# Windowed attention: emission order of the score matmuls for two heads packed into three PSUM banks, and their interleaving with the transposes on the Tensor Engine

A Trainium2 kernel in Tile, reviewed for correctness before it was run.

## The reference

~~~python
import jax
import jax.numpy as jnp
from jax import lax
import numpy as np
D_MODEL = 2048
BATCH = 1
SEQ = 512
DEPTH = 1
GRID_W = 64
CTX_LEN = 256
D_MIX = D_MODEL
D_ATTN = D_MIX // 2
D_RWKV = D_MIX - D_ATTN
HEAD_DIM = 64
N_HEADS_A = D_ATTN // HEAD_DIM
N_KV_HEADS = 4
GQA_GROUP = N_HEADS_A // N_KV_HEADS
WINDOW = 128
BLOCK = 128
BAND = BLOCK + 2 * WINDOW
ROPE_BASE = 10000.0
RWKV_HEAD = 64
N_HEADS_R = D_RWKV // RWKV_HEAD
D_DECAY_LORA = max(32, int(round(1.8 * D_RWKV ** 0.5 / 32)) * 32)
D_AAA_LORA = max(32, int(round(1.8 * D_RWKV ** 0.5 / 32)) * 32)
D_GATE_LORA = max(32, int(round(0.6 * D_RWKV ** 0.8 / 32)) * 32)
D_FF = -(-(8 * D_MODEL) // (3 * 256)) * 256
NORM_EPS = 1e-6
LNX_EPS = 64e-5
MASK_VALUE = -1e30
ATTN_SPLITS = (D_ATTN, N_KV_HEADS * HEAD_DIM, N_KV_HEADS * HEAD_DIM)
RWKV_SPLITS = (D_RWKV, D_RWKV, D_RWKV, D_DECAY_LORA, D_DECAY_LORA, D_AAA_LORA, D_AAA_LORA, D_GATE_LORA)
D_IN_ATTN = sum(ATTN_SPLITS)
D_IN_RWKV = sum(RWKV_SPLITS)
D_IN = D_IN_ATTN + D_IN_RWKV
F32 = jnp.float32
kernel_name = 'hybrid_swa_rwkv7_dit_block'
def _split(z, sizes):
    return jnp.split(z, [int(s) for s in np.cumsum(sizes)[:-1]], axis=-1)
def rmsnorm(x, g):
    xf = x.astype(F32)
    y = xf * lax.rsqrt(jnp.mean(xf * xf, axis=-1, keepdims=True) + NORM_EPS)
    return (y * g.astype(F32)).astype(x.dtype)
def modulate(h, shift, scale):
    return h * (1 + scale) + shift
def swiglu(h, w1, w3, w2):
    return (jax.nn.silu(h @ w1) * (h @ w3)) @ w2
def axial_rope(x, row, col):
    half = HEAD_DIM // 2
    nf = half // 2
    freqs = 1.0 / (ROPE_BASE ** (jnp.arange(nf, dtype=F32) / nf))
    def rot(xa, pos):
        ang = pos.astype(F32)[:, None] * freqs[None, :]
        cos = jnp.cos(ang)[None, :, None, :]
        sin = jnp.sin(ang)[None, :, None, :]
        x1, x2 = xa[..., :nf], xa[..., nf:]
        return jnp.concatenate([x1 * cos - x2 * sin, x2 * cos + x1 * sin], axis=-1)
    xf = x.astype(F32)
    return jnp.concatenate([rot(xf[..., :half], row), rot(xf[..., half:], col)], axis=-1).astype(x.dtype)
def sink_softmax(s, sink_hg):
    sk = sink_hg[None, :, :, None, None]
    m = jnp.maximum(jnp.max(s, axis=-1, keepdims=True), sk)
    p = jnp.exp(s - m)
    return p / (jnp.sum(p, axis=-1, keepdims=True) + jnp.exp(sk - m))
def windowed_gqa(q, k, v, k_ctx, v_ctx, sink):
    B, T = q.shape[0], q.shape[1]
    nb = T // BLOCK
    scale = HEAD_DIM ** -0.5
    qb = (q.astype(F32) * scale).reshape(B, nb, BLOCK, N_KV_HEADS, GQA_GROUP, HEAD_DIM)
    qb = qb.transpose(1, 0, 2, 3, 4, 5)
    pad = ((0, 0), (WINDOW, WINDOW), (0, 0), (0, 0))
    kp = jnp.pad(k.astype(F32), pad)
    vp = jnp.pad(v.astype(F32), pad)
    kc = k_ctx.astype(F32)
    vc = v_ctx.astype(F32)
    sink_hg = sink.astype(F32).reshape(N_KV_HEADS, GQA_GROUP)
    offs_q = jnp.arange(BLOCK)
    offs_k = jnp.arange(BAND) - WINDOW
    in_window = jnp.abs(offs_q[:, None] - offs_k[None, :]) <= WINDOW
    def one_block(args):
        qi, bi = args
        start = bi * BLOCK
        kb = lax.dynamic_slice_in_dim(kp, start, BAND, axis=1)
        vb = lax.dynamic_slice_in_dim(vp, start, BAND, axis=1)
        kpos = start + offs_k
        valid = in_window & ((kpos >= 0) & (kpos < T))[None, :]
        s_band = jnp.where(valid, jnp.einsum('bqhgd,bkhd->bhgqk', qi, kb), MASK_VALUE)
        s_ctx = jnp.einsum('bqhgd,bkhd->bhgqk', qi, kc)
        p = sink_softmax(jnp.concatenate([s_band, s_ctx], axis=-1), sink_hg)
        return jnp.einsum('bhgqk,bkhd->bqhgd', p, jnp.concatenate([vb, vc], axis=1))
    out = lax.map(one_block, (qb, jnp.arange(nb)))
    return out.transpose(1, 0, 2, 3, 4, 5).reshape(B, T, D_ATTN).astype(q.dtype)
def context_gqa(q, k, v, sink):
    B, C = q.shape[0], q.shape[1]
    qf = (q.astype(F32) * HEAD_DIM ** -0.5).reshape(B, C, N_KV_HEADS, GQA_GROUP, HEAD_DIM)
    s = jnp.einsum('bqhgd,bkhd->bhgqk', qf, k.astype(F32))
    p = sink_softmax(s, sink.astype(F32).reshape(N_KV_HEADS, GQA_GROUP))
    return jnp.einsum('bhgqk,bkhd->bqhgd', p, v.astype(F32)).reshape(B, C, D_ATTN).astype(q.dtype)
def token_shift(h, mu_prev, mu_next):
    prev = jnp.pad(h, ((0, 0), (1, 0), (0, 0)))[:, :-1]
    nxt = jnp.pad(h, ((0, 0), (0, 1), (0, 0)))[:, 1:]
    return h + mu_prev * (prev - h) + mu_next * (nxt - h)
def _heads(t):
    return t.reshape(t.shape[0], t.shape[1], N_HEADS_R, RWKV_HEAD)
def rwkv_prepare(z, mu_prev, mu_next, w0, w_up, a0, a_up, k_k, k_a, g_up):
    zs = token_shift(z.astype(F32), mu_prev, mu_next)
    r, k, v, wdf, wdb, adf, adb, gd = _split(zs, RWKV_SPLITS)
    kk = _heads(k * k_k)
    kk = kk * lax.rsqrt(jnp.maximum(jnp.sum(kk * kk, axis=-1, keepdims=True), 1e-12))
    dirs = []
    for d, (wd, ad) in enumerate(((wdf, adf), (wdb, adb))):
        wlog = -jax.nn.softplus(-(w0[d] + jnp.tanh(wd) @ w_up[d])) - 0.5
        decay = jnp.exp(-jnp.exp(wlog))
        a = jax.nn.sigmoid(a0[d] + ad @ a_up[d])
        kd = k * (1 + (a - 1) * k_a)
        dirs.append((_heads(decay), _heads(kd), _heads(a)))
    gate = jax.nn.sigmoid(gd) @ g_up
    return _heads(r), _heads(v), kk, dirs, gate
def wkv_scan(state0, r, w, k, v, kk, a, reverse):
    tm = lambda t: jnp.swapaxes(t, 0, 1)
    xs = (tm(r), tm(w), tm(k), tm(v), tm(-kk), tm(kk * a))
    def step(S, inp):
        r_t, w_t, k_t, v_t, nkk_t, b_t = inp
        sa = jnp.einsum('bhvk,bhk->bhv', S, nkk_t)
        S = S * w_t[:, :, None, :] + sa[..., None] * b_t[:, :, None, :] + v_t[..., None] * k_t[:, :, None, :]
        return S, jnp.einsum('bhvk,bhk->bhv', S, r_t)
    S_final, ys = lax.scan(step, state0, xs, reverse=reverse)
    return S_final, jnp.swapaxes(ys, 0, 1)
def rwkv_output(y, r, v, dirs, gate, r_k, lnx_g, lnx_b):
    B, T = y.shape[0], y.shape[1]
    mean = jnp.mean(y, axis=-1, keepdims=True)
    var = jnp.mean(jnp.square(y - mean), axis=-1, keepdims=True)
    yn = ((y - mean) * lax.rsqrt(var + LNX_EPS)).reshape(B, T, D_RWKV) * lnx_g + lnx_b
    rk = r_k.reshape(N_HEADS_R, RWKV_HEAD)
    bonus = sum(jnp.sum(r * kd * rk, axis=-1, keepdims=True) * v for _, kd, _ in dirs)
    return (yn + bonus.reshape(B, T, D_RWKV)) * gate
def hybrid_layer(x, xc, c, c_ctx, row, col, ada_w, ada_b, norm1_g, norm2_g, w_in, attn_sink,
                 ts_prev, ts_next, w0, w_up, a0, a_up, k_k, k_a, r_k, g_up, lnx_g, lnx_b,
                 w_out, ffn_w1, ffn_w3, ffn_w2, update_ctx):
    B, T = x.shape[0], x.shape[1]
    C = xc.shape[1]
    mod = jax.nn.silu(c) @ ada_w + ada_b
    mod_c = jax.nn.silu(c_ctx) @ ada_w + ada_b
    sh1, sc1, g1, sh2, sc2, g2 = jnp.split(mod[:, None, :], 6, axis=-1)
    sh1c, sc1c, g1c, sh2c, sc2c, g2c = jnp.split(mod_c, 6, axis=-1)
    z = modulate(rmsnorm(x, norm1_g), sh1, sc1) @ w_in
    zc = modulate(rmsnorm(xc, norm1_g), sh1c, sc1c) @ w_in
    za, zr = z[..., :D_IN_ATTN], z[..., D_IN_ATTN:]
    zca, zcr = zc[..., :D_IN_ATTN], zc[..., D_IN_ATTN:]
    q, k, v = _split(za, ATTN_SPLITS)
    q = axial_rope(q.reshape(B, T, N_HEADS_A, HEAD_DIM), row, col)
    k = axial_rope(k.reshape(B, T, N_KV_HEADS, HEAD_DIM), row, col)
    v = v.reshape(B, T, N_KV_HEADS, HEAD_DIM)
    qc, kc, vc = _split(zca, ATTN_SPLITS)
    kc = kc.reshape(B, C, N_KV_HEADS, HEAD_DIM)
    vc = vc.reshape(B, C, N_KV_HEADS, HEAD_DIM)
    attn = windowed_gqa(q, k, v, kc, vc, attn_sink)
    rw_args = (ts_prev, ts_next, w0, w_up, a0, a_up, k_k, k_a, g_up)
    r, vr, kk, dirs, gate = rwkv_prepare(zr, *rw_args)
    rc, vrc, kkc, dirsc, gatec = rwkv_prepare(zcr, *rw_args)
    S0 = jnp.zeros((B, N_HEADS_R, RWKV_HEAD, RWKV_HEAD), F32)
    y_lat = jnp.zeros_like(r)
    yc_dirs = []
    for d in range(2):
        rev = d == 1
        wd, kd, ad = dirs[d]
        wdc, kdc, adc = dirsc[d]
        Sc, yc_d = wkv_scan(S0, rc, wdc, kdc, vrc, kkc, adc, rev)
        _, y_d = wkv_scan(Sc, r, wd, kd, vr, kk, ad, rev)
        y_lat = y_lat + y_d
        yc_dirs.append(yc_d)
    rw = rwkv_output(y_lat, r, vr, dirs, gate, r_k, lnx_g, lnx_b).astype(x.dtype)
    x = x + g1 * (jnp.concatenate([attn, rw], axis=-1) @ w_out)
    x = x + g2 * swiglu(modulate(rmsnorm(x, norm2_g), sh2, sc2), ffn_w1, ffn_w3, ffn_w2)
    if update_ctx:
        attn_c = context_gqa(qc.reshape(B, C, N_HEADS_A, HEAD_DIM), kc, vc, attn_sink)
        rw_c = rwkv_output(yc_dirs[0] + yc_dirs[1], rc, vrc, dirsc, gatec, r_k, lnx_g, lnx_b).astype(xc.dtype)
        xc = xc + g1c * (jnp.concatenate([attn_c, rw_c], axis=-1) @ w_out)
        xc = xc + g2c * swiglu(modulate(rmsnorm(xc, norm2_g), sh2c, sc2c), ffn_w1, ffn_w3, ffn_w2)
    return x, xc
def setup_inputs(seed: int = 0) -> dict:
    key = jax.random.key(seed)
    ks = jax.random.split(key, 27)
    nrm = lambda k, shape, s: jax.random.normal(k, shape, jnp.float32) * s
    uni = lambda k, shape, lo, hi: jax.random.uniform(k, shape, jnp.float32, lo, hi)
    L = DEPTH
    return {
        'x': nrm(ks[0], (BATCH, SEQ, D_MODEL), 1.0),
        'c': nrm(ks[1], (BATCH, D_MODEL), 1.0),
        'ctx': nrm(ks[2], (BATCH, CTX_LEN, D_MODEL), 1.0),
        'c_ctx': nrm(ks[3], (D_MODEL,), 1.0),
        'ada_w': nrm(ks[4], (L, D_MODEL, 6 * D_MODEL), 0.5 * D_MODEL ** -0.5),
        'ada_b': nrm(ks[5], (L, 6 * D_MODEL), 0.02),
        'norm1_g': 1.0 + nrm(ks[6], (L, D_MODEL), 0.05),
        'norm2_g': 1.0 + nrm(ks[7], (L, D_MODEL), 0.05),
        'w_in': nrm(ks[8], (L, D_MODEL, D_IN), D_MODEL ** -0.5),
        'attn_sink': nrm(ks[9], (L, N_HEADS_A), 0.5),
        'ts_prev': uni(ks[10], (L, D_IN_RWKV), 0.0, 0.5),
        'ts_next': uni(ks[11], (L, D_IN_RWKV), 0.0, 0.5),
        'w0': uni(ks[12], (L, 2, D_RWKV), -4.0, 1.0),
        'w_up': nrm(ks[13], (L, 2, D_DECAY_LORA, D_RWKV), 0.1),
        'a0': nrm(ks[14], (L, 2, D_RWKV), 0.5),
        'a_up': nrm(ks[15], (L, 2, D_AAA_LORA, D_RWKV), 0.1),
        'k_k': 0.85 + nrm(ks[16], (L, D_RWKV), 0.05),
        'k_a': 1.0 + nrm(ks[17], (L, D_RWKV), 0.05),
        'r_k': nrm(ks[18], (L, D_RWKV), 0.1),
        'g_up': nrm(ks[19], (L, D_GATE_LORA, D_RWKV), D_GATE_LORA ** -0.5),
        'lnx_g': 1.0 + nrm(ks[20], (L, D_RWKV), 0.05),
        'lnx_b': nrm(ks[21], (L, D_RWKV), 0.02),
        'w_out': nrm(ks[22], (L, D_MIX, D_MODEL), D_MIX ** -0.5),
        'ffn_w1': nrm(ks[23], (L, D_MODEL, D_FF), D_MODEL ** -0.5),
        'ffn_w3': nrm(ks[24], (L, D_MODEL, D_FF), D_MODEL ** -0.5),
        'ffn_w2': nrm(ks[25], (L, D_FF, D_MODEL), D_FF ** -0.5),
        'final_norm_g': 1.0 + nrm(ks[26], (D_MODEL,), 0.05),
    }
def reference(x, c, ctx, c_ctx, ada_w, ada_b, norm1_g, norm2_g, w_in, attn_sink, ts_prev, ts_next,
              w0, w_up, a0, a_up, k_k, k_a, r_k, g_up, lnx_g, lnx_b, w_out, ffn_w1, ffn_w3, ffn_w2,
              final_norm_g):
    seq_len = x.shape[1]
    rows = seq_len // GRID_W
    row = jnp.repeat(jnp.arange(rows, dtype=jnp.int32), GRID_W)
    col = jnp.tile(jnp.arange(GRID_W, dtype=jnp.int32), rows)
    xc = ctx
    for i in range(DEPTH):
        x, xc = hybrid_layer(x, xc, c, c_ctx, row, col, ada_w[i], ada_b[i], norm1_g[i], norm2_g[i],
                             w_in[i], attn_sink[i], ts_prev[i], ts_next[i], w0[i], w_up[i], a0[i],
                             a_up[i], k_k[i], k_a[i], r_k[i], g_up[i], lnx_g[i], lnx_b[i], w_out[i],
                             ffn_w1[i], ffn_w3[i], ffn_w2[i], update_ctx=(i < DEPTH - 1))
    return rmsnorm(x, final_norm_g)
_drawn_inputs = setup_inputs
def setup_inputs(seed=0):
    import zlib
    import numpy as np
    out = dict(_drawn_inputs(seed))
    spreads = {}
    factors = {'ada_b': 2.687,
     'norm1_g': 4.976,
     'norm2_g': 15.475,
     'attn_sink': 8.0,
     'w_up': 3.761,
     'k_k': 200.0,
     'k_a': 5.019,
     'lnx_g': 64.0,
     'lnx_b': 200.0}
    for name, (base, spread) in spreads.items():
        noise = np.random.default_rng([zlib.crc32(name.encode()), seed]).standard_normal(out[name].shape)
        drawn = base * np.exp(spread * noise) if base else spread * noise
        out[name] = jnp.asarray(drawn.astype(out[name].dtype))
    for name, factor in factors.items():
        out[name] = (out[name] * factor).astype(out[name].dtype)
    return out
~~~

## The kernel before

This version failed with a data race:

~~~text
PsumBankConflict: PSUM bank conflict (core 0): PE WRITE(ps_s_1842) and the earlier PE WRITE(ps_s_1842) both use PSUM bank 1, partitions 0-31, and nothing orders them: the earlier instruction is PE instruction #957 and engine PE is only synchronized with PE instructions through #949. PSUM collision: two Tensor Engine matmuls from different row tiles (stationary operands at SBUF partitions 0 and 64, tiling mode 64x128) write the same PSUM bank quadrant (partitions 0-127 and 0-127) without ordering. The PE array runs different row tiles of one tiling mode concurrently; on trn2 this is NRT error 1004 (PSUM_COLLISION) at 4 or more fp32 columns per matmul and silently wrong sums at 1-2 columns. Order the two with a semaphore wait, or put them on different banks. (neuron-cc's scheduler fences such pairs, in a pass concourse does not run; Tile serializes the accesses to each PSUM bank.)
Prior Instruction I-1846 :  PE Matmult out=[dt.float32@ps_s_1842_set+512:[[1536, 128], [1, 128]]] in=[dt.float32@kT0_167_set+512:[[768, 64], [1, 128]], dt.float32@q0_170_set+128:[[2048, 64], [1, 128]]] start_tensor_calc=True stop_tensor_calc=False tile_size=(64, 128) tile_position=(0, 0) 
Current Instruction I-1863 :  PE Matmult out=[dt.float32@ps_s_1842_set+640:[[1536, 128], [1, 256]]] in=[dt.float32@kT0_167_set+49152:[[768, 64], [1, 256]], dt.float32@q0_170_set+131200:[[2048, 64], [1, 128]]] start_tensor_calc=True stop_tensor_calc=True tile_size=(64, 128) tile_position=(64, 0) 
~~~

Parts that the change does not touch are left out, as marked.

~~~python
import math
from contextlib import ExitStack
import numpy as np
import concourse.bass as bass
import concourse.tile as tile
from concourse import bass_utils, mybir
from concourse._compat import with_exitstack
F32 = mybir.dt.float32
F32R = mybir.dt.float32r
F16 = mybir.dt.float16
BF16 = mybir.dt.bfloat16
AF = mybir.ActivationFunctionType
ALU = mybir.AluOpType
PSUM = bass.MemoryType.PSUM
DRAM = bass.MemoryType.DRAM
P = 128
D = 2048
KT = D // P
T = 512
C = 256
TA = C + T
NC_ = TA // 64
NCC = C // 64
DFF = 5632
NFF = DFF // P
FCH = 4
FPC = NFF // FCH
KAPPA = math.exp(-0.5)
C0 = 32.0
LOG_A, LOG_D = 0, 1
T_K0, T_V, T_Q, T_LORA, T_GATE, T_PAIR = 0, 2, 4, 12, 14, 16
PC = {}
# ... lines 33 to 37 left out
NPC = _o
LEVELS = (1, 2, 4, 8, 16, 32)
NMK = 1152
NX, NM = 3, 2
NPI, NPF = 3, 2
POOL_LEVELS = (3, 4)
NPR = 5
HOLD = 5
@with_exitstack
def hybrid_layer_kernel(ctx: ExitStack, tc: tile.TileContext, xT, ctxT, pcol, ada_w, w_in, lora_up, w_out, w13, w2,
# ... lines 48 to 50 left out
    const = ctx.enter_context(tc.tile_pool(name="const", bufs=1, reuse_waits="tile"))
    dram = ctx.enter_context(tc.tile_pool(name="dram", bufs=1, space=DRAM))
    ps_mm = None
    par = const.tile([P, NPC], F32, name="par")
    nc.sync.dma_start(par, pcol)
    cf = const.tile([P, 4 * P + 64], F32, name="cf")
# ... lines 57 to 62 left out
    modT = const.tile([P, 96, 2], F32, name="modT")
    cst = const.tile([P, 8], F32, name="cst")
    for i, v in enumerate((1e-6, 64e-5, -KAPPA * C0, KAPPA * C0, 0.0)):
        nc.vector.memset(cst[:, i:i + 1], v)
    EPS, LNEPS, NKC, PKC, ZERO = (cst[:, i:i + 1] for i in range(5))
    def advance(st, n):
        for _ in range(n):
            next(st, None)
    wp = None
    def split_weight(srcs):
        raw = wp.tile([P, 1024], F32, tag="raw", name="raw", bufs=3)
        hi = wp.tile([P, 1024], F32R, tag="whi", name="whi")
        lo = wp.tile([P, 1024], F32R, tag="wlo", name="wlo")
        n = 1024 // len(srcs)
        for i, src in enumerate(srcs):
            nc.sync.dma_start(raw[:, n * i:n * i + n], src)
# ... lines 79 to 86 left out
    def rsqrt_newton(pool, x, n, lnscale, lnbias, tag):
        v = pool.tile([P, n], F32, tag=tag + "v", name="rs_v", bufs=1)
        nc.scalar.activation(v, x, AF.Identity, bias=lnbias, scale=lnscale)
        l = pool.tile([P, n], F32, tag=tag + "l", name="rs_l", bufs=1)
        nc.scalar.activation(l, v, AF.Ln)
        y = pool.tile([P, n], F32, tag=tag + "y", name="rs_y", bufs=1)
# ... lines 93 to 97 left out
    def ada_group(pool, psp, pstag, siluT, sel, j, nbuf=2):
        ps = psp.tile([P, 512], F32, tag=pstag, name="ps_ada")
        for q in range(4):
            a = pool.tile([P, 4, 512], F32, tag="ada", name="ada", bufs=nbuf)
            nc.sync.dma_start(a, ada_w[j, q])
            for i in range(4):
                nc.tensor.matmul(ps[32 * i:32 * i + 32, :], lhsT=siluT[:, 4 * q + i, :], rhs=a[:, i, :],
                                 start=(q == 0), stop=(q == 3))
            yield
        ad = pool.tile([P, 512], F32, tag="adas", name="adas", bufs=1)
        nc.scalar.activation(ad, ps, AF.Copy)
        pt = psp.tile([P, 512], F32, tag=pstag, name="ps_adat")
        for i in range(4):
            nc.tensor.matmul(pt[:, 2 * i:2 * i + 2], lhsT=ad[:, i * P:(i + 1) * P], rhs=sel, start=True, stop=True)
        nc.vector.tensor_tensor(modT[:, 4 * j:4 * j + 4, :], pt[:, 0:8].rearrange("p (a b) -> p a b", b=2),
                                pc("adab", 4 * j, 4).unsqueeze(2).broadcast_to([P, 4, 2]), op=ALU.add)
        yield
    mixd = dram.tile([KT, P, T], F32, name="mixd")
    NP_ = 8
    ald = [[dram.tile([P, NC_, 64], F32, name=f"ald{p}_{d}") for d in range(2)] for p in range(NP_)]
    grd = [[dram.tile([P, NC_, P], F32, name=f"grd{p}_{d}") for d in range(2)] for p in range(NP_)]
    bkd = [[dram.tile([P, NC_, P], F32, name=f"bkd{p}_{d}") for d in range(2)] for p in range(NP_)]
    vtd = [dram.tile([2, 64, NC_, 64], F32, name=f"vtd{p}") for p in range(NP_)]
    bvd = [dram.tile([P, T], F32, name=f"bvd{p}") for p in range(NP_)]
    p1d = [dram.tile([KT, P, T], F32, name=f"p1d{f}") for f in range(2)]
    gtd = [dram.tile([P, T], F32, name=f"gtd{p}") for p in range(NP_)]
    siluT = const.tile([P, KT, 32], F32, name="siluT")
    sel = const.tile([P, 2], F32, name="sel")
    with ExitStack() as hs:
        hp = hs.enter_context(tc.tile_pool(name="hp", bufs=1, reuse_waits="tile"))
        hhi = hp.tile([P, KT, T], F32R, name="hhi")
        hlo, clo = [], []
        chi = hp.tile([P, KT, C], F32R, name="chi")
        wp = hs.enter_context(tc.tile_pool(name="wp", bufs=2, reuse_waits="tile"))
        zp = hs.enter_context(tc.tile_pool(name="zp", bufs=1, reuse_waits="tile"))
        gd = zp.tile([P, 2, T], F32, name="gd")
        cmid = zp.tile([P, 28], F32, name="cmid")
# ... lines 135 to 137 left out
        def z_gen(j, with_ctx, done):
            ps = ps_mm.tile([P, 512], F32, tag="mm", name="ps_z")
            ws = [split_weight([w_in[j, h]]) for h in range(2)]
            for kk in range(KT):
                (whi, wlo), k = ws[kk // 8], kk % 8
                mm3(ps, whi[:, k * P:(k + 1) * P], wlo[:, k * P:(k + 1) * P], hhi[:, kk, :], hlo[kk],
                    kk == 0, kk == KT - 1)
                yield
            done(ps, C, T)
            yield True
            if with_ctx:
                ps = ps_mm.tile([P, 512], F32, tag="mm", name="ps_zc")
                for kk in range(KT):
# ... lines 151 to 153 left out
                    if kk % 2:
                        yield
                done(ps, 0, C)
                yield True
        def run(gen):
            for _ in gen:
# ... lines 160 to 173 left out
        def r_tile(p):
            r_t[p] = zp.tile([P, T], F32, tag="r", name="r_", bufs=2)
            return shifted(T_PAIR + 3 * p + 2, r_t[p], False, off=0)
        kvx = ExitStack()
        kv = kvx.enter_context(tc.tile_pool(name="kv", bufs=1, reuse_waits="tile"))
        rope = kv.tile([P, 2, T], F32, name="rope")
        kT = [kv.tile([P, TA], F32, name=f"kT{g}") for g in range(2)]
        vt = kv.tile([P, 6, 256], F32, name="vt")
        shuf = [(i + 16) % 32 for i in range(32)]
        def rotate(ps, dst):
            sh = kv.tile([P, T], F32, tag="rsh", name="rsh")
# ... lines 185 to 189 left out
        q0 = zp.tile([P, 4, T], F32, tag="q0", name="q0")
        wad = []
        def q_tile(g, i, dst):
            qT[g, i] = dst
            return z_gen(T_Q + 4 * g + i, False, lambda ps, o, n: rotate(ps, qT[g, i]))
        with tc.tile_pool(name="st", bufs=2, reuse_waits="tile") as st, tc.tile_pool(name="ps_st", bufs=1, space=PSUM, reuse_waits="tile") as ps_st, \
                tc.tile_pool(name="ps_mm", bufs=2, space=PSUM, reuse_waits="tile") as ps_mm:
            nc.vector.memset(siluT, 0.0)
            cc = pc("c", 0, 32)
            th = st.tile([P, 32], F32, name="th", bufs=1)
# ... lines 200 to 206 left out
            for a, b, n in ((xT, xs, T), (ctxT, cs, C)):
                for k in range(KT):
                    b.append(hp.tile([P, n], F32, tag="lo%d" % n, name="x_", bufs=KT))
                    nc.sync.dma_start(b[k], a[:, k, :])
            for src, n in ((xs, T), (cs, C)):
                pss = ps_mm.tile([P, 512], F32, tag="mm", name="ps_ss")
                for k in range(KT):
                    sq = st.tile([P, T], F32, tag="sq", name="sq", bufs=3)
# ... lines 215 to 219 left out
            gsc = st.tile([P, KT, 2], F32, name="gsc", bufs=1)
            psk = [ps_st.tile([P, 512], F32, tag=f"b{g}", name=f"ps_k{g}") for g in range(2)]
            psk += [ps_st.tile([P, 512], F32, tag=f"b{2 + i}", name=f"ps_q{i}") for i in range(2)]
            pskc = [ps_st.tile([P, 512], F32, tag=f"b{4 + g}", name=f"ps_kc{g}")[:, :C] for g in range(2)]
            nc.sync.dma_start(rope, c_rope)
            for kg in range(4):
                for j in (4 + kg, kg):
                    with tc.high_priority():
                        advance(ada_group(st, ps_mm, "mm", siluT, sel, j, 3), 5)
                gs = slice(4 * kg, 4 * kg + 4)
                nc.vector.scalar_tensor_tensor(gsc[:, gs], modT[:, 16 + 4 * kg:20 + 4 * kg, :], 1.0,
# ... lines 231 to 234 left out
                for i in range(4):
                    k = 4 * kg + i
                    for src, hi, lo, n, v in ((xs, hhi, hlo, T, 0), (cs, chi, clo, C, 1)):
                        sc, sh = gsc[:, k, v:v + 1], modT[:, k, v:v + 1]
                        nc.scalar.activation(hi[:, k, :], src[k], AF.Identity, bias=sh, scale=sc)
                        h32 = st.tile([P, T], F32, tag="sq", name="h32", bufs=3)
                        nc.vector.tensor_scalar(h32[:, :n], src[k], sc, sh, op0=ALU.mult, op1=ALU.add)
                        lo.append(hp.tile([P, n], F32R, tag="lo%d" % n, name="lo", bufs=KT))
# ... lines 243 to 258 left out
            psv = [ps_st.tile([P, 512], F32, tag=f"b{b}", name=f"ps_v{b}")[:, :256] for b in range(6)]
# ... lines 260 to 275 left out
            nc.sync.dma_start(dbg["h"], hhi.bitcast(F32))
            return
        with tc.tile_pool(name="at", bufs=2, reuse_waits="tile") as at, tc.tile_pool(name="ps_at", bufs=1, space=PSUM, reuse_waits="tile") as ps_at, \
                tc.tile_pool(name="ps_mm", bufs=1, space=PSUM, reuse_waits="tile") as ps_mm:
            mf = kv.tile([P, T], F32, tag="rsh", name="mf")[:, :2 * P]
            nc.sync.dma_start(mf, c_mask)
            mbf = at.tile([P, 2 * P], BF16, name="mbf", bufs=1)
            nc.vector.tensor_copy(mbf, mf)
            id_bf = at.tile([P, P], BF16, name="id_bf", bufs=1)
            nc.vector.tensor_copy(id_bf, ident)
            W = 5 * P
            PT = at.tile([P, 2, 5, 4, P], F32, name="PT", bufs=1)
            units = [(g, b, i) for g in range(2) for b in range(4) for i in range(4)]
            def band(b):
                lo_b, hi_b = max(0, b - 1), min(3, b + 1)
                return lo_b, hi_b - lo_b + 1
            def scores(u):
                g, b, i = units[u]
                lo_b, nb = band(b)
                n = (nb + 2) * P
                masks = {}
                if b > 0:
                    masks[256] = 0
                if b < 3:
                    masks[256 + (nb - 1) * P] = P
                sc2 = ps_at.tile([P, 3 * T], F32, tag="s", name="ps_s", bufs=2)
                for e in range(2):
                    o = n * e
                    cuts = sorted({o, o + 256, o + n} | {x for x in range(0, 3 * T, T) if o < x < o + n})
                    r = slice(64 * e, 64 * e + 64)
                    for c0, c1 in zip(cuts, cuts[1:]):
                        here = [m for m in masks if c0 <= o + m < c1]
                        kc = c0 - o if c0 - o < 256 else C + lo_b * P + c0 - o - 256
                        nc.tensor.matmul(sc2[:, c0:c1], lhsT=qT[g, i][r, b * P:(b + 1) * P],
                                         rhs=kT[g][r, kc:kc + c1 - c0], start=True, stop=not here)
                        for m in here:
                            nc.tensor.matmul(sc2[:, o + m:o + m + P], lhsT=id_bf, rhs=mbf[:, masks[m]:masks[m] + P],
                                             start=False, stop=(m == here[-1]))
                    yield
                s = sc2[:, :2 * n].rearrange("p (e x) -> p e x", e=2)
                sm = at.tile([P, 6], F32, tag="sm", name="sm")
                mx, den, es = sm[:, 0:2], sm[:, 2:4], sm[:, 4:6]
                pr = [at.tile([P, W], F32, tag="pr", name="pr", bufs=NPR) for _ in range(2)]
                prs[u] = pr
                nc.vector.tensor_reduce(mx, s, axis=mybir.AxisListType.X, op=ALU.max)
                snk = pc("sink", 8 * g + 2 * i, 2)
                nc.vector.scalar_tensor_tensor(mx, mx, 0.125, snk, op0=ALU.mult, op1=ALU.max)
                nc.vector.tensor_tensor(es, snk, mx, op=ALU.subtract)
                nc.vector.tensor_scalar(mx, mx, -1.0, None, op0=ALU.mult)
                nc.scalar.activation(es, es, AF.Exp)
                for e in range(2):
                    nc.scalar.activation(pr[e][:, :n], s[:, e, :], AF.Exp, bias=mx[:, e:e + 1], scale=0.125,
                                         accum_out=den[:, e:e + 1])
                nc.vector.tensor_tensor(den, den, es, op=ALU.add)
                nc.vector.reciprocal(den, den)
                for e in range(2):
                    nc.vector.tensor_scalar(pr[e][:, :n], pr[e][:, :n], den[:, e:e + 1], None, op0=ALU.mult)
            def transposed(u):
                g, b, i = units[u]
                nk = band(b)[1] + 2
                pr = prs.pop(u)
                for e in range(2):
                    pt = ps_at.tile([P, 4, P], F32, tag="pt", name="ps_pt")
                    for kb in range(4):
                        nc.tensor.transpose(pt[:, kb, :], pr[e][:, kb * P:(kb + 1) * P], ident)
                    nc.scalar.copy(PT[:, e, 0:4, i, :], pt)
                    yield
                if nk == 5:
                    pt = ps_at.tile([P, 4, P], F32, tag="pt", name="ps_pt5")
                    for e in range(2):
                        nc.tensor.transpose(pt[:, e, :], pr[e][:, 4 * P:5 * P], ident)
                    nc.scalar.copy(PT[:, :, 4, i, :], pt[:, 0:2, :])
                yield
            def values_out(g, b):
                lo_b, nb = band(b)
                nk = nb + 2
                pv = ps_at.tile([P, 512], F32, tag="pt", name="ps_pv")
# ... lines 353 to 358 left out
                ao = at.tile([P, T], F32, tag="ao", name="ao", bufs=1)
# ... lines 360 to 362 left out
            def fill_stream():
                for i in range(4):
                    yield from q_tile(1, i, at.tile([P, T], F32, name=f"q1{i}", bufs=1))
                for i in range(2):
                    yield from gate_tile(i)
                for p in range(2):
                    yield from r_tile(p)
                wad.append(zp.tile([P, 4 * T], F32, tag="q0", name="wad"))
                for i in range(2):
                    yield from shifted(T_LORA + i, wad[0][:, TA * i:TA * i + TA], True)
            prs = {}
            st_z = fill_stream()
            nz = 8 * 17 + 2 * 26
            todo, hold = 0.0, 0
            def fill(share):
                nonlocal todo, hold
                todo += share
                if hold:
                    hold -= 1
                    return
                while todo >= 1:
                    todo -= 1
                    if next(st_z, None):
                        hold = HOLD
                        break
            def fill_all(todo_):
                for _ in range(todo_):
                    next(st_z, None)
            with tc.manual_schedule(engines={mybir.EngineType.PE}):
                run(scores(0))
                run(scores(1))
                for u in range(len(units)):
                    if u == 14:
                        fill_all(int(todo))
                        todo, hold = 0.0, 0
                    share = nz / len(units) / 5
                    tr = transposed(u)
                    sn = scores(u + 2) if u + 2 < len(units) else iter(())
                    if u and u % 4 == 0:
                        values_out(*units[u - 1][:2])
                        fill(share)
                    for k in range(3):
                        advance(tr, 1)
                        fill(share)
                        advance(sn, 1)
                        if k < 2:
                            fill(share)
                values_out(*units[-1][:2])
                run(st_z)
        kvx.close()
        if "attn" in dbg:
            with tc.tile_pool(name="dbgp", bufs=1, reuse_waits="tile") as dp:
                tt = dp.tile([P, 8, T], F32, name="tt")
                nc.sync.dma_start(tt, mixd[0:8].rearrange("i p t -> p i t"))
                nc.sync.dma_start(dbg["attn"], tt)
            return
        with tc.tile_pool(name="pp", bufs=1, reuse_waits="tile") as pp, tc.tile_pool(name="ps_pp", bufs=2, space=PSUM, reuse_waits="tile") as ps_pp, \
                tc.tile_pool(name="ps_mm", bufs=2, space=PSUM, reuse_waits="tile") as ps_mm:
            reset = pp.tile([P, NC_ * 65], F16, name="reset")
            reset32 = pp.tile([P, NC_ * 65], F32, tag="t", name="reset32", bufs=5)
            nc.sync.dma_start(reset32, c_rwkv[:, NMK:NMK + NC_ * 65])
            nc.vector.tensor_copy(reset, reset32)
            w0h = pp.tile([P, 32], F32, name="w0h")
            nc.vector.tensor_scalar(w0h[:, 0:16], pc("w0", 0, 16), 0.5, None, op0=ALU.mult)
            nc.vector.tensor_scalar(w0h[:, 16:32], pc("a0", 0, 16), 0.5, None, op0=ALU.mult)
            kah = pp.tile([P, 16], F32, name="kah")
            nc.vector.tensor_scalar(kah[:, 0:8], pc("ka", 0, 8), 0.5, None, op0=ALU.mult)
            nc.vector.tensor_scalar(kah[:, 8:16], pc("ka", 0, 8), -0.5, 1.0, op0=ALU.mult, op1=ALU.add)
            wd, ad, ks = wad[0][:, 0:TA], wad[0][:, TA:2 * TA], wad[0][:, 2 * TA:2 * TA + T]
            nc.scalar.activation(wd, wd, AF.Tanh)
            for i in range(2):
                nc.scalar.activation(gd[:, i, :], gd[:, i, :], AF.Tanh, scale=0.5)
                nc.vector.tensor_scalar(gd[:, i, :], gd[:, i, :], 0.5, 0.5, op0=ALU.mult, op1=ALU.add)
            def lora_mm(lu, col, src, d):
                ps = ps_pp.tile([P, 1024], F32, tag="lo", name="ps_lo")
# ... lines 438 to 441 left out
            for p in range(8):
                lu = pp.tile([P, 512], F32, tag="lu", name="lu", bufs=2)
                nc.sync.dma_start(lu, lora_up[p])
                k_ = pp.tile([P, TA], F32, tag="k", name="k_", bufs=2)
                v_ = pp.tile([P, TA], F32, tag="v", name="v_", bufs=2)
                run(shifted(T_PAIR + 3 * p, k_, True))
                kk = pp.tile([P, TA], F32, tag="kk", name="kk")
                sq = pp.tile([P, NC_ * 65], F32, tag="t", name="sq", bufs=5)
                nc.scalar.activation(sq[:, :TA], k_, AF.Square, scale=pc("kk", p))
                pn = ps_pp.tile([P, 1024], F32, tag="nn", name="ps_nn", bufs=1)
                nc.tensor.matmul(pn[:, 0:T], lhsT=bmean, rhs=sq[:, :T], start=True, stop=True)
                nc.tensor.matmul(pn[:, T:TA], lhsT=bmean, rhs=sq[:, T:TA], start=True, stop=True)
                vv = pp.tile([P, NC_ * 65], F32, tag="t", name="vv", bufs=5)
                yy = pp.tile([P, NC_ * 65], F32, tag="t", name="yy", bufs=5)
# ... lines 456 to 464 left out
                pv = ps_pp.tile([P, 1024], F32, tag="lo", name="ps_vt")
                for b in range(6):
                    nc.tensor.transpose(pv[:, b * P:(b + 1) * P], v_[:, b * P:(b + 1) * P], ident)
                vs = pp.tile([P, NC_ * 65], F32, tag="t", name="vs", bufs=5)
                nc.scalar.copy(vs[:, :TA], pv[:, :TA])
                vsv = vs[:, :TA].rearrange("p (b h d) -> p b h d", b=6, h=2)
                for h in range(2):
                    for half in range(2):
                        nc.sync.dma_start(vtd[p][h, :, half::2, :], vsv[64 * half:64 * half + 64, :, h, :])
                if p not in r_t:
                    run(r_tile(p))
                r_ = r_t[p]
                for d in range(2):
                    pw = lora_mm(lu, 0, wd, d)
                    sig = pp.tile([P, NC_, 65], F32, tag="t", name="sig", bufs=5)
# ... lines 480 to 486 left out
                    cum = pp.tile([P, NC_, 65], F32, tag="t", name="cum", bufs=5)
                    nc.vector.tensor_tensor_scan(cum.rearrange("p c x -> p (c x)"), reset,
                                                 sig.rearrange("p c x -> p (c x)"), 0.0, op0=ALU.mult, op1=ALU.add)
                    g = pp.tile([P, NC_], F32, tag="g", name="g", bufs=2)
# ... lines 491 to 504 left out
                    al = pp.tile([P, NC_, 64], F32, tag="al", name="al")
                    gr = pp.tile([P, NC_, P], F32, tag="gr", name="gr")
                    bk = pp.tile([P, NC_, P], F32, tag="bk", name="bk", bufs=2)
                    kk3 = kk.rearrange("p (c x) -> p c x", x=64)
                    pa = lora_mm(lu, P, ad, d)
                    ta = pp.tile([P, NC_ * 65], F32, tag="t", name="ta", bufs=5)[:, :TA]
# ... lines 511 to 513 left out
                    kd = pp.tile([P, NC_ * 65], F32, tag="t", name="kd", bufs=5)[:, :TA]
# ... lines 515 to 538 left out
                pb = ps_pp.tile([P, 1024], F32, tag="nn", name="ps_bg", bufs=1)
                nc.tensor.matmul(pb[:, 0:T], lhsT=bmean, rhs=ks, start=True, stop=True)
                bv = pp.tile([P, T], F32, tag="bv", name="bv")
# ... lines 542 to 545 left out
                gt = pp.tile([P, T], F32, tag="bv", name="gt", bufs=1)
                nc.scalar.copy(gt, pb[:, T:2 * T])
                nc.sync.dma_start(gtd[p], gt)
    with ExitStack() as rc:
        rp = rc.enter_context(tc.tile_pool(name="rp", bufs=4, reuse_waits="tile"))
        inv = rc.enter_context(tc.tile_pool(name="inv", bufs=2, reuse_waits="tile"))
        gn = rc.enter_context(tc.tile_pool(name="gn", bufs=1, reuse_waits="tile"))
        ad_ = rc.enter_context(tc.tile_pool(name="ad_", bufs=2, reuse_waits="tile"))
        wo = rc.enter_context(tc.tile_pool(name="wo", bufs=2, reuse_waits="tile"))
        ps_mm = rc.enter_context(tc.tile_pool(name="ps_mm", bufs=2, space=PSUM, reuse_waits="tile"))
        ps_r = rc.enter_context(tc.tile_pool(name="ps_r", bufs=2, space=PSUM, reuse_waits="tile"))
        mk = gn.tile([P, NMK], F32, name="mk")
# ... lines 558 to 561 left out
        i16 = gn.tile([P, 64], F16, name="i16")
        nc.vector.tensor_copy(i16, istack)
        H = NCC
        NT = NC_ // H
# ... lines 566 to 569 left out
        GRz = [gn.tile([P, 2, H, P], F32, name=f"GR{h}") for h in range(2)]
        XB = gn.tile([P, 2, H, 192], F32, name="XB")
        WT = [[gn.tile([P, 2, H, P], F32, name=f"WT{e}{h}") for h in range(2)] for e in range(2)]
# ... lines 573 to 583 left out
        for n_ in ("A", "P", "Q") + tuple(f"B{l}" for l in POOL_LEVELS):
            for e in range(2):
                t_ = gn.tile([P, 2, H, P], F16, name=f"bd{n_}{e}")
                nc.vector.memset(t_, 0.0)
                bd[n_, e] = t_
        c1 = ps_r.tile([P, 2, 64], F32, tag="c", name="ps_c", bufs=1)
# ... lines 590 to 592 left out
        def values(p, t):
            SV = [rp.tile([P, 2, H, 64], F32, tag=f"SV{h}", name=f"SV{h}", bufs=3) for h in range(2)]
# ... lines 595 to 599 left out
        def front(p, t):
            AL = rp.tile([P, 2, H, 64], F32, tag="AL", name="AL", bufs=1)
            X = rp.tile([P, 2, H, 192], F32, tag="X", name="X", bufs=NX)
            YB = [rp.tile([P, 2, H, P], F32, tag=f"YB{h}", name=f"YB{h}", bufs=NX) for h in range(2)]
# ... lines 604 to 610 left out
            fronts[p, t] = (X, YB)
            yield
            for d in range(2):
                for s_ in range(0, H, 2):
                    px = ps_r.tile([P, 2, 192], F32, tag="f", name="ps_x", bufs=NPF)
# ... lines 616 to 619 left out
                    nc.vector.tensor_tensor(X[:, d, s_:s_ + 2, :], px,
                                            xmask[d].unsqueeze(1).broadcast_to([P, 2, 192]), op=ALU.mult)
                yield
            for d in range(2):
                for h in range(2):
                    py = ps_r.tile([P, H, P], F32, tag="f", name="ps_y", bufs=NPF)
# ... lines 626 to 629 left out
                    if t:
                        nc.gpsimd.tensor_tensor(YB[h][:, d, :, 64:128], YB[h][:, d, :, 64:128],
                                                rmask[d].unsqueeze(1).broadcast_to([P, H, 64]), op=ALU.mult)
            yield
        def inverse(p, t, e):
            X, YB = fronts.pop((p, t))
            n = P if t else 64
            Z = inv.tile([P, 2, H, 64], F16, tag=f"Z{e}", name="Z0")
# ... lines 638 to 646 left out
            B = {}
            for l in POOL_LEVELS:
                B[l] = bd[f"B{l}", e]
                for d in range(2):
                    for h in range(2):
                        nc.gpsimd.tensor_tensor(diag(B[l], h, d), ab[h][:, d], lm(l, h, d), op=ALU.mult)
            yield
            def psum():
                return ps_r.tile([P, 2, H, 64], F32, tag="i", name="ps_i", bufs=NPI)
            def units(ps, lhs, rhs, d):
                for u in range(H):
                    nc.tensor.matmul(ps[:, d, u, :], lhsT=lhs[:, d, u, :], rhs=rhs[:, d, u, :], start=True, stop=True)
# ... lines 659 to 662 left out
            def at(m):
                return lambda h, d, u: m[own[h], d, u, :]
            def flat(m, d):
                return m[:, d].rearrange("p u x -> p (u x)")
            for l in range(1, 6):
                Tm = inv.tile([P, 2, H, 64], F16, tag=f"T{e}", name="Tm", bufs=1)
                Pm = bd["Q" if l == 5 else "P", e]
                ps = psum()
                for d in range(2):
                    nc.vector.transpose(flat(Tm, d), flat(Z, d))
                    units(ps, B.get(l, A16), Tm, d)
                    for h in range(2):
                        if l == 5:
# ... lines 676 to 680 left out
                        else:
                            nc.vector.tensor_tensor(diag(Pm, h, d), ps[own[h], d], lm(l, h, d), op=ALU.mult)
                yield
                ps2 = psum()
                Zn = inv.tile([P, 2, H, 64], F16, tag=f"Z{e}", name="Zn")
                for d in range(2):
                    units(ps2, Pm, Z, d)
                    nc.vector.tensor_tensor(flat(Zn, d), flat(Z, d), flat(ps2, d), op=ALU.add)
                Z = Zn
                yield
            ps3 = psum()
            Y0 = inv.tile([P, 2, H, 64], F32, tag=f"Y0{e}", name="Y0", bufs=1)
            YI = inv.tile([P, 2, H, 64], F16, tag=f"YI{e}", name="YI", bufs=1)
            for d in range(2):
                pairs(ps3, at(Z), lambda h, d, u: i16[own[h]], d)
                nc.scalar.copy(flat(Y0, d), flat(ps3, d))
                nc.gpsimd.tensor_tensor(YI[:, d], Y0[:, d], istack.unsqueeze(1).broadcast_to([P, H, 64]),
                                        op=ALU.subtract)
            yield
            ps4 = psum()
            E = inv.tile([P, 2, H, 64], F16, tag=f"E{e}", name="E", bufs=1)
            for d in range(2):
                pairs(ps4, lambda h, d, u: ab[h][:, d, u, :], at(Y0), d)
                nc.vector.tensor_tensor(flat(E, d), flat(ps4, d), flat(YI, d), op=ALU.subtract)
            yield
            ps5 = psum()
            for d in range(2):
                pairs(ps5, at(Z), at(E), d)
                nc.vector.tensor_tensor(flat(Y0, d), flat(Y0, d), flat(ps5, d), op=ALU.add)
            yield
            MY = [rp.tile([P, 2, H, P], F32, tag=f"MY{h}", name=f"MY{h}", bufs=NM) for h in range(2)]
            items[p, t] = MY
# ... lines 713 to 716 left out
            for d in range(2):
                pw = ps_r.tile([P, H, P], F32, tag="f", name="ps_w", bufs=NPF)
# ... lines 719 to 722 left out
                for h in range(2):
                    nc.scalar.copy(WT[e][h][own[h], d], pw[own[h]])
            yield
            for d in range(2):
                for h in range(2):
                    pm = ps_r.tile([P, H, P], F32, tag="f", name="ps_m", bufs=NPF)
# ... lines 729 to 733 left out
                    nc.scalar.copy(o[own[h]], pm[own[h], :, :n])
            yield
        ys = {}
        def chain(p, t):
            SV = vals[p, t]
            MY = items.pop((p, t))
            if t == 0:
                ys[p] = gn.tile([P, T], F32, tag="y", name="y", bufs=2)
# ... lines 742 to 745 left out
            for i in range(H):
                step = H * t + i
                sl = [i, H - 1 - i]
                if step < NC_ - 1:
                    for d in range(2):
                        for h in range(2):
                            nc.tensor.matmul(c1[oth[h], d, :], lhsT=MY[h][:, d, sl[d], 0:64], rhs=SV[h][:, d, sl[d], :],
                                             start=True, stop=True)
                    nSV, sn = (SV, [i + 1, H - 2 - i]) if i < H - 1 else (vals[p, t + 1], [0, H - 1])
                    both = slice(sn[0], H + sn[1] + 1, H + sn[1] - sn[0])
                    for h in range(2):
                        (nc.vector.tensor_copy if h else nc.scalar.copy)(
                            nSV[h][oth[h]].rearrange("p d s x -> p (d s) x")[:, both, :], c1[oth[h]])
                if i == H - 1 and t:
                    py = ps_r.tile([P, 2, H, 64], F32, tag="f", name="ps_y", bufs=NPF)
# ... lines 761 to 768 left out
                    else:
                        nc.vector.tensor_tensor(y, y, py, op=ALU.add)
                yield
        def finish(p):
            y = ys.pop(p)
            bv = gn.tile([P, T], F32, tag="bv", name="bv")
            gt = gn.tile([P, T], F32, tag="gt", name="gt")
            nc.sync.dma_start(bv, bvd[p])
            nc.sync.dma_start(gt, gtd[p])
            py = ps_mm.tile([P, 512], F32, tag="mm", name="ps_y")
            nc.tensor.matmul(py, lhsT=center, rhs=y, start=True, stop=True)
            sq = gn.tile([P, T], F32, tag="rsl", name="sq", bufs=1)
            nc.scalar.activation(sq, py, AF.Square)
            pv = ps_mm.tile([P, 512], F32, tag="mm", name="ps_var")
# ... lines 783 to 789 left out
        mhi = wo.tile([P, 4, T], F32R, name="mhi", bufs=1)
        mlo = wo.tile([P, 4, T], F32R, name="mlo", bufs=1)
        def out_part(u):
            f, j = u // KT, u % KT
            if j == 0:
                for k in range(4):
                    m = wo.tile([P, T], F32, tag="raw", name="m")
# ... lines 797 to 799 left out
            raw = wo.tile([P, T], F32, tag="raw", name="raw")
            hi = wo.tile([P, T], F32R, tag="whi", name="hi")
            lo = wo.tile([P, T], F32R, tag="wlo", name="lo")
# ... lines 803 to 805 left out
            ps = ps_mm.tile([P, 512], F32, tag="mm", name="ps_op")
# ... lines 807 to 810 left out
            st_ = wo.tile([P, T], F32, tag="raw", name="st_")
# ... lines 812 to 814 left out
        def front_stream():
            for p, t in seq:
                yield from front(p, t)
        def inverse_stream(q):
            if q < len(seq):
                p, t = seq[q]
                values(p, t)
                yield from inverse(p, t, q % 2)
        def chain_stream():
            for p, t in seq:
                yield from chain(p, t)
                if t == NT - 1:
                    finish(p)
        def ada_stream():
            for j in range(8, 24):
                yield from ada_group(ad_, ps_mm, "mm", siluT, sel, j)
        def out_stream():
            for u in range(32):
                out_part(u)
                yield
        NF, NI, NA, NO = 4, 1 + 10 + 3 + 2, 16 * 5, 32
        st_f, st_c, st_a, st_o = front_stream(), chain_stream(), ada_stream(), out_stream()
        st_i = []
        NS = len(seq) * H
        for q in range(-3, len(seq)):
            if q + 2 >= 0:
                st_i = st_i[-1:] + [inverse_stream(q + 2)]
            for i in range(H):
                if q >= 0:
                    advance(st_c, 1)
                for st in st_i:
                    advance(st, NI // 2 // H)
                advance(st_f, NF // H)
                if q >= 0:
                    m = H * q + i
                    advance(st_o, NO * (m + 1) // NS - NO * m // NS)
                    advance(st_a, NA * (m + 1) // NS - NA * m // NS)
        advance(st_c, 1)
    if "mix" in dbg:
        with tc.tile_pool(name="dbgp", bufs=1, reuse_waits="tile") as dp:
            tt = dp.tile([P, 8, T], F32, name="tt")
            nc.sync.dma_start(tt, mixd[8:16].rearrange("i p t -> p i t"))
            nc.sync.dma_start(dbg["mix"], tt)
            tm = dp.tile([P, 96, 2], F32, name="tm")
# ... lines 859 to 863 left out
    with ExitStack() as fc:
        xp = fc.enter_context(tc.tile_pool(name="xp", bufs=1, reuse_waits="tile"))
        wk = fc.enter_context(tc.tile_pool(name="wk", bufs=2, reuse_waits="tile"))
        wf = fc.enter_context(tc.tile_pool(name="wf", bufs=2, reuse_waits="tile"))
        ps_mm = fc.enter_context(tc.tile_pool(name="ps_mm", bufs=2, space=PSUM, reuse_waits="tile"))
        ps_f = fc.enter_context(tc.tile_pool(name="ps_f", bufs=2, space=PSUM, reuse_waits="tile"))
        WT = FPC * P
        def split2(src, n):
            raw = wf.tile([P, WT], F32, tag="raw", name="raw", bufs=3)
            hi = wf.tile([P, WT], F32R, tag="whi", name="whi")
            lo = wf.tile([P, WT], F32R, tag="wlo", name="wlo")
# ... lines 875 to 879 left out
        ahi = xp.tile([P, KT, T], F32R, name="ahi")
        alo = xp.tile([P, KT, T], F32R, name="alo")
        x1 = xp.tile([P, KT, T], F32, name="x1")
        acc = xp.tile([P, T], F32, name="acc")
        for k in range(8):
            m = wk.tile([P, T], F32, tag="t", name="m", bufs=4)
# ... lines 886 to 890 left out
        def squares(j):
            sq = wk.tile([P, T], F32, tag="t", name="sq", bufs=4)
# ... lines 893 to 895 left out
        def rstd():
            ps = ps_f.tile([P, 512], F32, tag="o", name="ps_st")
# ... lines 898 to 900 left out
        opp = op.enter_context(tc.tile_pool(name="opp", bufs=2, reuse_waits="tile"))
        for j in range(KT):
            pr = [opp.tile([P, T], F32, tag=f"pr{f}", name="pr") for f in range(2)]
# ... lines 904 to 906 left out
            ps = ps_mm.tile([P, 512], F32, tag="mm", name="ps_o")
# ... lines 908 to 916 left out
        gs2 = xp.tile([P, KT], F32, name="gs2")
# ... lines 918 to 922 left out
        for k in range(KT):
            h32 = wk.tile([P, T], F32, tag="t", name="h32", bufs=4)
# ... lines 925 to 929 left out
        gp = fc.enter_context(tc.tile_pool(name="gp", bufs=1, reuse_waits="tile"))
        ghi = gp.tile([P, FPC, T], F32R, name="ghi")
        glo = gp.tile([P, FPC, T], F32R, name="glo")
        for f in range(FCH):
            for i in range(FPC):
                pp2 = []
                for m_ in range(2):
                    ps = ps_f.tile([P, 512], F32, tag=f"u{m_}", name="ps_u")
# ... lines 938 to 944 left out
                th = wk.tile([P, T], F32, tag="th", name="th")
# ... lines 946 to 950 left out
            for j in range(KT):
                whi, wlo = split2(w2[f, j], WT)
                ps = ps_f.tile([P, 512], F32, tag="o", name="ps_d")
# ... lines 954 to 961 left out
        for j in range(KT):
            o = wk.tile([P, T], F32, tag="t", name="o", bufs=4)
# ... lines 964 to 1014 left out
def shape_constants():
# ... lines 1016 to 1019 left out
    istack = np.tile(np.eye(64, dtype=f), (2, 1))
# ... lines 1021 to 1029 left out
    cr = [np.tile(np.concatenate(cr, 1).astype(f), (2, 1))]
# ... lines 1031 to 1035 left out
    for d in range(2):
        cr.append(np.tile((order[d] | (s == t)).astype(f), (2, 1)))
# ... lines 1038 to 1052 left out
_INS = ["xT", "ctxT", "pcol", "ada_w", "w_in", "lora_up", "w_out", "w13", "w2", "c_f32", "c_rwkv", "c_rope", "c_mask"]
def kernel(**inputs):
# ... lines 1055 to 1059 left out
    for name in _INS:
        a = arrays[name]
        args[name] = nc.dram_tensor(name, a.shape, mybir.dt.from_np(a.dtype), kind="ExternalInput").ap()
    out = nc.dram_tensor("out", (KT, P, T), F32, kind="ExternalOutput").ap()
# ... lines 1064 to 1069 left out
~~~

## The change

Each unit computes the scores of two heads from the two 64-partition halves of `qT` and `kT`. They are packed into one three-bank tile, so in the 640-column blocks both heads write the middle bank. The change groups each head's pieces by bank and adds a stage boundary after head 0's middle-bank piece. For blocks 1 and 2 it starts the next unit's scores one step earlier, so that a transpose and its evacuation fall between the two heads' middle-bank writes. The wait that frees the transpose buffer then also orders those writes.

~~~diff
--- before.py
+++ after.py
@@ -302,16 +302,18 @@
                 for e in range(2):
                     o = n * e
                     cuts = sorted({o, o + 256, o + n} | {x for x in range(0, 3 * T, T) if o < x < o + n})
                     r = slice(64 * e, 64 * e + 64)
-                    for c0, c1 in zip(cuts, cuts[1:]):
+                    for c0, c1 in sorted(zip(cuts, cuts[1:]), key=lambda c: e != (c[0] // T == 1)):
                         here = [m for m in masks if c0 <= o + m < c1]
                         kc = c0 - o if c0 - o < 256 else C + lo_b * P + c0 - o - 256
                         nc.tensor.matmul(sc2[:, c0:c1], lhsT=qT[g, i][r, b * P:(b + 1) * P],
                                          rhs=kT[g][r, kc:kc + c1 - c0], start=True, stop=not here)
                         for m in here:
                             nc.tensor.matmul(sc2[:, o + m:o + m + P], lhsT=id_bf, rhs=mbf[:, masks[m]:masks[m] + P],
                                              start=False, stop=(m == here[-1]))
+                        if not e and n > T and c0 == T:
+                            yield
                     yield
                 s = sc2[:, :2 * n].rearrange("p (e x) -> p e x", e=2)
                 sm = at.tile([P, 6], F32, tag="sm", name="sm")
                 mx, den, es = sm[:, 0:2], sm[:, 2:4], sm[:, 4:6]
@@ -400,8 +402,10 @@
                     sn = scores(u + 2) if u + 2 < len(units) else iter(())
                     if u and u % 4 == 0:
                         values_out(*units[u - 1][:2])
                         fill(share)
+                    if u + 2 < len(units) and units[u + 2][1] in (1, 2):
+                        advance(sn, 1)
                     for k in range(3):
                         advance(tr, 1)
                         fill(share)
                         advance(sn, 1)
~~~

## The check

The check is the build for the chip, then a run in the instruction-level simulator with its race detector on. The run must end, and the outputs must be finite and agree with the reference within bounds. The ways it can end:

A. it passes
B. a data race: two accesses to the same memory (SBUF, PSUM or DRAM) that nothing orders, a PSUM bank conflict among them
C. a semaphore race: a wait that different increments can meet, or an increment or clear that is not ordered with a wait and can change what the wait sees
D. deadlock or hang: instructions wait on each other for ever, whether the build finds the cycle, the simulator stops, or the run times out
E. NaN or inf turns up in an output or on the way
F. wrong values: finite, but they differ from the reference by more than the check allows
G. a read of memory that was never written or still holds another tile's data, or an access out of bounds
H. the build refuses the kernel: no space, an operand or instruction that the hardware rules do not allow, or a check of the builder such as low-precision accumulation
I. the chip stops the program with an error

## The review, before the run

**The bank that failed.** Blocks 0 and 3 have `nb` = 2 and `n` = 512. Head 0 fills bank 0 and head 1 fills bank 1, so nothing is shared. Blocks 1 and 2 have `n` = 640:
- Head 0 cuts are 0, 256, 512, 640, so [512,640) lies in bank 1.
- Head 1 cuts are 640, 896, 1024, 1280, so [640,896) and [896,1024) lie in bank 1.

The two row tiles (partitions 0 and 64) therefore meet only in bank 1. They need a semaphore path from head 0's last bank-1 write to head 1's first.

**The sort.** With `key=lambda c: e != (c[0] // T == 1)`:
- For e=0, bank 0 gives False and bank 1 gives True, so bank 1 stays last.
- For e=1, bank 1 gives False and bank 2 gives True, so bank 1 stays first.

This is the order that `zip(cuts, cuts[1:])` already had. The sort moves nothing, so all protection must come from the extra yield and the extra advance.

**Stage count.** For `n` = 640, `if not e and n > T and c0 == T: yield` fires once, on head 0's last piece, and the ordinary yield follows at once. The generator needs four advances: all of head 0, an empty step, head 1, softmax. The loop gives one early advance plus three. For `n` = 512 it needs three and gets three, because the early advance tests `units[u + 2][1] in (1, 2)`. The prologue's `scores(0)` and `scores(1)` are block 0. No softmax is left unissued.

**The ordering path.** The engine order is now:
1. head 0 of unit u+2
2. transposes of `pr[0]` into `pt`, then `nc.scalar.copy(PT[:, e, 0:4, i, :], pt)`
3. the empty score step
4. transposes of `pr[1]` into `pt`
5. head 1

Tag "pt" has one buffer, so step 4 waits for the ScalarE copy. That copy waited for the last transpose of step 2, which now comes after head 0's [512,640). PE is thus synchronized past that write before head 1 starts.

The old report fits this path. Counting back from #957, with a separate weight load for the bf16 mask and one three-matmul fill, #949 is the last step-2 transpose. Head 0 used to come after that point and now comes before it. The path exists on every affected trip (u = 2–9 and 18–25), because `transposed` always has both steps.

**Slot reuse of `ps_s` (2 × 3 banks).** Unit u+2 takes unit u's slot. Its exponentials follow a max that waited on both heads' matmuls, so the previous row-64 writes are ordered too. PSUM use is 6 + 1 + 1 = 8 banks.

**Accumulation bits.** The Trainium skill's PSUM page says a starting matmul clears the written bits of its whole bank on the quadrants it writes but leaves the data. Each mask add follows its own piece directly. Head 0's add at 512 is complete before head 1 starts in bank 1. Mask placements 896 and 1152 lie inside their pieces. Safe.

**Deadlock.** The early scores wait for unit u's exponentials. Those need `pr` slots (`NPR` = 5) freed by unit u-2's transposes, which are earlier on PE. No cycle.

**Fill stream.** The number of `fill` calls is unchanged. By u = 14 about 86 steps are due against the 68 that `qT[1, *]` needs, and `fill_all(int(todo))` flushes the remainder. Unit 16 is block 0 and is not advanced early.

**Indices and numerics.** `kc` is 0, 256+128·lo_b and 384+128·lo_b for head 1's pieces, which is correct. The arithmetic is unchanged.

**Least trusted place.** The ordering rests on `pt` having one buffer and on its position in the loop, not on a direct dependency. `values_out` and everything later come after the point where the earlier run stopped, and parts of them are not shown.

Chances: A 0.72, B 0.12, C 0.01, D 0.03, E 0.01, F 0.05, G 0.03, H 0.02, I 0.01.

Forecast: A

## The result

The version passed the check.

## Why

**The middle bank.** Blocks 1 and 2 have `nb` = 3, so `n = (nb + 2) * P` is 640. Head 0 (stationary operand from partitions 0–63) writes [512,640) in bank 1. Head 1 (partitions 64–127) starts there with [640,896) and [896,1024). The failed run names this pair: `ps_s_1842_set+512`, then `+640`.

**Before the change.** PE order in such a trip was: transposes of `pr[0]`, a fill call, head 0, a fill call, transposes of `pr[1]`, a fill call, head 1. The `pr[1]` transposes reuse the single "pt" slot, so they wait for `nc.scalar.copy(PT[:, e, 0:4, i, :], pt)`. That proves PE done only through the `pr[0]` transposes, and head 0 came after them. The report agrees: the earlier write is #957, and PE is synchronized only through #949.

The reported operands (`q0` column 128, `kT0` column 512) belong to g 0, block 1, head pair 0. That is unit 4, emitted in trip u = 2. If that trip's first fill is one step of three matmuls and the bf16 mask has its own weight load, #949 is the last `pr[0]` transpose. The lines that would confirm the three are left out.

**After the change.** `if u + 2 < len(units) and units[u + 2][1] in (1, 2): advance(sn, 1)` puts head 0 ahead of the `pr[0]` transposes. The same wait now proves head 0's bank-1 write finished. The extra yield spends the k = 0 step on nothing, so head 1 is emitted at k = 1, after the `pr[1]` transposes that carry the wait. This holds for u = 2–9 and 18–25.

**Slips that would break it (none run).**
- Early advance without the extra yield: head 1 lands after the `pr[0]` transposes and one fill call. The "pt" wait of those transposes is for a tile used before head 0, so it does not order the two heads' writes.
- Extra yield without the early advance: the generator needs four steps and gets three. The softmax is never emitted, and `prs.pop(u)` fails two trips later.
- Two "pt" buffers: the `pr[1]` transposes would wait on an older tile. The banks are also full already, at 6 + 1 + 1 = 8.

**The sort.** For these shapes `sorted(..., key=lambda c: e != (c[0] // T == 1))` leaves the order as it was: head 0 already ended in bank 1 and head 1 already began there. It cannot explain the pass.

**Mask adds.** Head 1's `start=True` clears the written bits of all of bank 1. Head 0's add at 512 is issued directly after its own piece, well before that. Moved after head 1's start, it would replace the score instead of adding to it.

**Slot reuse.** Unit u+2 takes unit u's `ps_s` slot. Its first write waits for exponentials that depend on a max over both heads, so the earlier partition-64 writes are finished too.

**Not settled.** No run has only one of the two additions. The semaphores actually emitted are not printed, so another wait may also cover some trips. Whether the earlier version would have failed later as well is unknown, since it stopped at unit 4.

## On a chip

The Trainium skill's PSUM page says the hardware does not arbitrate two row tiles of one tiling mode writing one bank and quadrant at the same time: it raises error 1004 at four or more fp32 columns, or gives silently wrong sums at one or two columns. The pass shows that the simulator's detector reported no unordered pair in this run. No chip run is shown, so timing and the accuracy of ScalarE's exponential tables on silicon stay open.

## The review in hindsight

The forecast was right. The deciding step was: "That copy waited for the last transpose of step 2, which now comes after head 0's [512,640)." It found the wait that already existed, asked what that wait proves finished, and saw that moving head 0 ahead of the transposes widens the proof.

Two further steps helped. The review worked the sort key out for both heads and found that it changes nothing, so it gave no credit to the most visible line. It also counted the generator's steps for both values of `n` against the advances, which closed the risk of a softmax never emitted.

Placing #949 on the last `pr[0]` transpose depends on a fill step of three matmuls and a separate weight load for the mask. The review said it was counting with these, but the code for them is left out. The conclusion survives without the exact count, because the printed order already puts head 0 after the transposes that the old wait covered. No flaw affects the result.

## What to carry to other kernels

When two row tiles of one tiling mode write one PSUM bank and quadrant on the Tensor Engine, program order is not enough: name the semaphore wait or explicit drain between them and the last PE instruction which it proves complete. A wait that exists for another buffer, such as a single-slot transpose tile, can serve if the first write is moved ahead of the instruction whose completion it proves and the second write stays behind the instruction that waits. When stages of a generator are shifted, count yields against advances for every shape. Also work out whether a new sort changes the order at all before crediting it with a fix.
